# A change to a kernel

A Trainium2 kernel in Tile for eight cores. Each change is traced through the code before it is run; then its result is given, and at the end why.

## The inputs

From the reference program:

~~~python
D_MODEL = 2048
BATCH = 1
SEQ = 512
DEPTH = 1
DEC_BATCH = 1
DEC_SEQ = 256
PAST_LEN = 128
ATTN_HEADS = 16
ATTN_HEAD_DIM = 128
ATTN_WIDTH = ATTN_HEADS * ATTN_HEAD_DIM
DILATED_PATTERNS = ((128, 1), (512, 4), (2048, 16))
N_BUCKETS = 32
BUCKET_MAX_DIST = 1024
SSM_HEADS = 32
SSM_HEAD_DIM = 64
SSM_WIDTH = SSM_HEADS * SSM_HEAD_DIM
SSM_GROUPS = 4
SSM_HEADS_PER_GROUP = SSM_HEADS // SSM_GROUPS
SSM_STATE = 128
CONV_WIDTH = 5
CHUNK = 128
CONV_CH = SSM_WIDTH + 2 * SSM_GROUPS * SSM_STATE
MIX_WIDTH = ATTN_WIDTH + SSM_WIDTH
IN_COLS = 4 * ATTN_WIDTH + SSM_WIDTH + CONV_CH + 2 * SSM_HEADS
EPS = 1e-6
kernel_name = "hybrid_dilated_attn_ssd_encoder"
_drawn_inputs = setup_float32
def setup_float32(seed: int = 0) -> dict:
    key = jax.random.key(0)
    ks = jax.random.split(key, 16)
    f32 = jnp.float32
    dt0 = jnp.exp(jax.random.uniform(ks[8], (DEPTH, SSM_HEADS), f32) * (math.log(0.1) - math.log(0.001))
                  + math.log(0.001))
    dt1 = jnp.exp(jax.random.uniform(ks[9], (DEPTH, SSM_HEADS), f32) * (math.log(0.1) - math.log(0.001))
                  + math.log(0.001))
    return {
        "x_prompt": jax.random.normal(ks[0], (BATCH, SEQ, D_MODEL), f32),
        "x_sample": jax.random.normal(ks[1], (DEC_BATCH, DEC_SEQ, D_MODEL), f32),
        "pre_norm_g": 1.0 + 0.1 * jax.random.normal(ks[2], (DEPTH, D_MODEL), f32),
        "w_in": jax.random.normal(ks[3], (DEPTH, D_MODEL, IN_COLS), f32) * D_MODEL ** -0.5,
        "rel_bias_table": 0.5 * jax.random.normal(ks[4], (N_BUCKETS, ATTN_HEADS), f32),
        "attn_norm_g": 1.0 + 0.1 * jax.random.normal(ks[5], (DEPTH, ATTN_WIDTH), f32),
        "conv_w": jax.random.normal(ks[6], (DEPTH, CONV_WIDTH, CONV_CH), f32) * CONV_WIDTH ** -0.5,
        "conv_b": 0.02 * jax.random.normal(ks[7], (DEPTH, CONV_CH), f32),
        "dt_bias_fwd": dt0 + jnp.log(-jnp.expm1(-dt0)),
        "dt_bias_bwd": dt1 + jnp.log(-jnp.expm1(-dt1)),
        "a_log_fwd": jnp.log(jax.random.uniform(ks[10], (DEPTH, SSM_HEADS), f32, 1.0, 16.0)),
        "a_log_bwd": jnp.log(jax.random.uniform(ks[11], (DEPTH, SSM_HEADS), f32, 1.0, 16.0)),
        "d_skip": 1.0 + 0.1 * jax.random.normal(ks[12], (DEPTH, SSM_HEADS), f32),
        "ssm_norm_g": 1.0 + 0.1 * jax.random.normal(ks[13], (DEPTH, SSM_WIDTH), f32),
        "w_out": jax.random.normal(ks[14], (DEPTH, MIX_WIDTH, D_MODEL), f32) * MIX_WIDTH ** -0.5,
        "post_norm_g": 1.0 + 0.1 * jax.random.normal(ks[15], (DEPTH, D_MODEL), f32),
    }
def setup_float32(seed=0):
    import zlib
    import numpy as np
    out = dict(_drawn_inputs(seed))
    spreads = {}
    factors = {'conv_b': 2.956}
    for name, (base, spread) in spreads.items():
        noise = np.random.default_rng([zlib.crc32(name.encode()), seed]).standard_normal(out[name].shape)
        drawn = base * np.exp(spread * noise) if base else spread * noise
        out[name] = __import__('jax').numpy.asarray(drawn.astype(out[name].dtype))
    for name, factor in factors.items():
        out[name] = (out[name] * factor).astype(out[name].dtype)
    return out
def setup_inputs():
    return {k: jnp.asarray(v).astype(jnp.bfloat16) for k, v in setup_float32(0).items()}
~~~

## The kernel

This version passes the check below. Parts that the changes do not touch are left out, as marked.

~~~python
import contextlib
import math
import numpy as np
import ml_dtypes
import concourse.bass as bass
from concourse import mybir
BF = mybir.dt.bfloat16
F32 = mybir.dt.float32
AF = mybir.ActivationFunctionType
OP = mybir.AluOpType
AX = mybir.AxisListType
G8 = [list(range(8))]
EPS = 1e-6
C8 = ("core_a", "core_b", "hbm")
def input_shard_spec():
    return {
        "rel_bias_table": (None, C8),
        "attn_norm_g": (None, C8),
        "dt_bias_fwd": (None, C8),
        "dt_bias_bwd": (None, C8),
        "a_log_fwd": (None, C8),
        "a_log_bwd": (None, C8),
# ... lines 23 to 27 left out
def _bucket(rel):
    nb, max_exact = 16, 8
    n = np.abs(rel)
    nf = np.maximum(n, 1).astype(np.float32)
    large = max_exact + (
        np.log(nf / np.float32(max_exact)).astype(np.float32)
        / np.float32(math.log(1024 / max_exact)) * np.float32(nb - max_exact)
    ).astype(np.int32)
    large = np.minimum(large, nb - 1)
    return np.where(rel > 0, nb, 0) + np.where(n < max_exact, n, large)
# ... lines 38 to 54 left out
def kernel(tc, ins, outs):
    nc = tc.nc
    with tc.manual_schedule():
        _body(tc, nc, ins, outs)
def _body(tc, nc, ins, outs):
# ... lines 60 to 64 left out
    scr = nc.dram_tensor("bias_scr", [2, 128, 1024], F32)
    SC = 1.0 / math.sqrt(128.0)
# ... lines 67 to 70 left out
    with contextlib.ExitStack() as st:
# ... lines 72 to 74 left out
        pj = st.enter_context(tc.psum_pool(name="pj", bufs=3))
        ptr = st.enter_context(tc.psum_pool(name="ptr", bufs=2))
        pe_ = st.enter_context(tc.psum_pool(name="pe", bufs=2))
        py = st.enter_context(tc.psum_pool(name="py", bufs=1))
        wps_stack = contextlib.ExitStack()
        wps = wps_stack.enter_context(tc.sbuf_pool(name="ssmw", bufs=2))
        x96 = cp.tile([128, 2048], BF, name="x96", tag="b4a")[0:96, :]
        sync.dma_start(out=x96[0:64, :], in_=xp[0, bass.ds(pid * 64, 64), :])
        sync.dma_start(out=x96[64:96, :], in_=xs_in[0, bass.ds(pid * 32, 32), :])
        mats = cp.tile([128, 6, 128], BF, name="mats")
        ident = mats[:, 0, :]
        prow = cp.tile([16, 128], BF, name="prow")
        tabb = cp.tile([35, 2], BF, name="tabb")
        oneh = cp.tile([35, 1024], BF, name="oneh")
        act.dma_start(out=ident, in_=mats_d[:, 0, :])
        act.dma_start(out=prow[:], in_=ins["pre_norm_g"][0].rearrange("(k p) -> k p", p=128))
        warm = wps.tile([128, 512], BF, name="warm", bufs=1)
        dve.memset(warm[:], 0.0)
        wact = cp.tile([1, 2], F32, name="wact")
        dve.memset(wact[:], 0.0)
        act.activation(wact[:, 0:1], wact[:, 1:2], AF.Sqrt)
        w_bc = cp.tile([128, 16, 128], BF, name="w_bc")
        def w_tile(name):
            return cp.tile([128, 16, 264], BF, name=name, tag="w256", bufs=3)
        def load_w(name, off):
            t = w_tile(name)[:, :, 0:256]
            for h in range(2):
                sync.dma_start(out=t[:, h * 8:(h + 1) * 8, :], in_=wsrc[:, h * 8:(h + 1) * 8, bass.ds(off, 256)])
            return t
        bv = w_tile("bvt")[:].rearrange("p a b -> p (a b)")[:, 0:4096].bitcast(F32).rearrange("p (h c) -> p h c", h=2)
        w_xs = w_tile("w_xs")[:, :, 0:256]
        def load_bcxs(k0, k1):
            hs = slice(k0, k1)
            sync.dma_start(out=w_bc[:, hs, :], in_=wsrc[:, hs, bass.ds(pid * 128 + 12288, 128)])
            sync.dma_start(out=w_xs[:, hs, :], in_=wsrc[:, hs, bass.ds(pid * 256 + 10240, 256)])
        load_bcxs(0, 4)
        qrow = cp.tile([22, 128], BF, name="qrow")
        def load_rows():
            cw, cb = ins["conv_w"], ins["conv_b"]
            sync.dma_start(out=qrow[0:10, :], in_=cw[0, :, bass.ds(pid * 256, 256)])
            sync.dma_start(out=qrow[10:15, :], in_=cw[0, :, bass.ds(pid * 128 + 2048, 128)])
            sync.dma_start(out=qrow[15:17, :], in_=cb[:, bass.ds(pid * 256, 256)])
            sync.dma_start(out=qrow[17:18, :], in_=cb[:, bass.ds(pid * 128 + 2048, 128)])
            sync.dma_start(out=qrow[18:20, :], in_=ins["attn_norm_g"][0].rearrange("(k p) -> k p", p=128))
            sync.dma_start(out=qrow[20:22, :], in_=ins["ssm_norm_g"][0].rearrange("(k p) -> k p", p=128))
        mhalf = cp.tile([128, 25], F32, name="mhalf")
        pool.memset(mhalf[:, 0:24], -0.5)
        pool.memset(mhalf[:, 24:25], EPS)
        tz = wps.tile([128, 6, 256], BF, name="tz", bufs=1)
        u = [wps.tile([128, 776], BF, name=f"u{i}", bufs=1) for i in range(3)]
# ... lines 125 to 131 left out
        ones32 = cp.tile([96, 128], F32, name="ones32")
        pool.memset(ones32[:], 1.0)
        wps_ = py.tile([128, 512], F32, name="warmps", tag="y")
        def warm_pe(n, w=512):
            for _ in range(n):
                pe.matmul(wps_[:, 0:w], lhsT=warm[:, 128:256], rhs=warm[:, 0:w], start=True, stop=True)
        warm_pe(6)
        gpre = cp.tile([128, 16], BF, name="gpre")
        tpg = ptr.tile([128, 8, 128], BF, name="tp", tag="tp")
        pe.transpose(tpg[:, 0, 0:16], prow[:], ident[0:16, 0:16])
        dve.tensor_copy(out=gpre[:], in_=tpg[:, 0, 0:16])
        hloc = cp.tile([128, 16, 96], BF, name="hloc", tag="b3")
        CH = ((0, 2), (2, 2), (4, 4), (8, 4), (12, 4))
        hTp = [hp.tile([128, n, 8, 64], BF, name=f"hTp{c}", offset=k0 * 1536) for c, (k0, n) in enumerate(CH)]
        hTs = [hp.tile([128, n, 8, 32], BF, name=f"hTs{c}", offset=k0 * 1536 + n * 1024) for c, (k0, n) in enumerate(CH)]
        where = {k: (c, k - k0) for c, (k0, n) in enumerate(CH) for k in range(k0, k0 + n)}
        r_p = cp.tile([128, 8, 64], F32, name="r_p")
        r_s = cp.tile([128, 8, 32], F32, name="r_s")
        with tc.collective(replica_groups=G8, shared_outs=[t[:] for t in hTp + hTs], sems=len(CH)) as cc:
            incs = []
            for c, (k0, nk) in enumerate(CH):
                tp = ptr.tile([128, 8, 128], BF, name="tp", tag="tp")
                for k in range(nk):
                    pe.transpose(tp[:, k, 0:96], x96[:, (k0 + k) * 128:(k0 + k + 1) * 128], ident[0:96, 0:96])
                dve.tensor_tensor(out=hloc[:, k0:k0 + nk, :], in0=tp[:, 0:nk, 0:96],
                                  in1=gpre[:, k0:k0 + nk].unsqueeze(2).broadcast_to([128, nk, 96]), op=OP.mult)
                if c in (1, 2, 3):
                    k1 = CH[c + 1][0]
# ... lines 160 to 162 left out
                r = cc.sems[c]
                n = cc.remote_dma_broadcast_einops(hTp[c][:], hloc[:, k0:k0 + nk, 0:64], remote_sem=r, repeat="R p k t -> S p k R t")
                n += cc.remote_dma_broadcast_einops(hTs[c][:], hloc[:, k0:k0 + nk, 64:96], remote_sem=r, repeat="R p k t -> S p k R t")
                incs.append(n)
            load_rows()
            ss = cp.tile([96, 2], F32, name="ssx")
            for j in range(2):
                act.activation(tz[0:96, 0:4, :].rearrange("p a b -> p (a b)"), x96[:, j * 1024:j * 1024 + 1024], AF.Square, accum_out=ss[:, j:j + 1])
            rx = cp.tile([96, 2], F32, name="rx")
# ... lines 172 to 174 left out
            rdiag = cp.tile([96, 96], F32, name="rdiag")
            dve.tensor_scalar(out=rdiag[:], in0=ident[0:96, 0:96], scalar1=rx[:, 1:2], scalar2=None, op0=OP.mult)
            def bias_mm(h):
                for i in range(2):
                    psv = ptr.tile([128, 512], F32, name="psv", tag="tp")
                    pe.matmul(psv[:], lhsT=tabb[:, h:h + 1].broadcast_to([35, 128]), rhs=oneh[:, i * 512:(i + 1) * 512], start=True, stop=True)
                    act.copy(bv[:, h, i * 512:(i + 1) * 512], psv[:])
            bias_mm(0)
            warm_pe(9)
            act.activation(wact[:, 0:1], wact[:, 1:2], AF.Exp)
            r_loc = cp.tile([128, 96], F32, name="r_loc")
            def row_norms():
                psr = ptr.tile([128, 512], F32, name="psr", tag="tp")
                pe.matmul(psr[:, 0:96], lhsT=ones32[:], rhs=rdiag[:], start=True, stop=True)
                dve.tensor_copy(out=r_loc[:], in_=psr[:, 0:96])
# ... lines 190 to 197 left out
        def h_prompt(k):
            return hTp[where[k][0]][:, where[k][1]].rearrange("p r t -> p (r t)")
        def h_sample(k):
            return hTs[where[k][0]][:, where[k][1]].rearrange("p r t -> p (r t)")
        def h_tok(k, t):
            if t < 4:
                return h_prompt(k)[:, t * 128:(t + 1) * 128]
            return h_sample(k)[:, (t - 4) * 128:(t - 3) * 128]
        cwf = cp.tile([128, 18], F32, name="cwf")
        gatt = cp.tile([128, 4], F32, name="gatt")
        gssm = gatt[:, 2:4]
        pa = [pj.tile([128, 512], F32, name="pa", tag="pj") for _ in range(3)]
        pb = [pe_.tile([128, 512], F32, name="pbe", tag="e") for _ in range(2)] + [py.tile([128, 256], F32, name="pby", tag="y")]
        def cw(i, n):
            j = (17 if n == 5 else 10 + n) if i == 0 else 14 + i if n == 5 else 2 * n + i - 1
            return cwf[:, j:j + 1]
        def evac_u(i):
            for src, (o, n, r_) in zip((pa[i], pb[i]), rT):
                dve.tensor_tensor(out=u[i][:, o + 2 + 4 * (o > 0):o + 2 + 4 * (o > 0) + n], in0=src[:, 0:n], in1=r_, op=OP.mult)
        for c, (k0, nk) in enumerate(CH):
            for i, (w, j) in enumerate(((w_bc, 0), (w_xs, 0), (w_xs, 1))):
                for k in range(k0, k0 + nk):
                    l = w[:, k, j * 128:(j + 1) * 128]
                    pe.matmul(pa[i][:], lhsT=l, rhs=h_prompt(k), start=k == 0, stop=k == 15)
                    pe.matmul(pb[i][:, 0:256], lhsT=l, rhs=h_sample(k), start=k == 0, stop=k == 15)
                if c == 0 and i == 2:
                    bias_mm(1)
                    row_norms()
# ... lines 226 to 233 left out
                    dtb = cp.tile([128, 8], BF, name="dtb")
                    alog = cp.tile([128, 8], BF, name="alog")
                    dsk = cp.tile([128, 4], BF, name="dsk")
# ... lines 237 to 241 left out
                    TB = cp.tile([128, 2, 896], F32, name="TB")
                    for h in range(2):
                        sync.dma_start(out=TB[:, h, :], in_=bass.AP(scr, h * 128 * 1024 + 127, [[1023, 128], [1, 896]]))
                if c == 3 and i == 0:
                    tpq = ptr.tile([128, 8, 128], BF, name="tp", tag="tp")
# ... lines 247 to 249 left out
        rn = cp.tile([128, 2, 6], F32, name="rn")
        rj = cp.tile([128, 128], F32, name="rj", tag="b4a")
        for t in range(6):
            src = rT[0][2][:, t * 128:(t + 1) * 128] if t < 4 else rT[1][2][:, (t - 4) * 128:(t - 3) * 128]
            dve.scalar_tensor_tensor(out=rj[:], in0=src, scalar=1.0, in1=ident, op0=OP.mult, op1=OP.mult, accum_out=rn[:, 0, t:t + 1])
        dve.tensor_scalar(out=rn[:, 1, :], in0=rn[:, 0, :], scalar1=0.5, scalar2=None, op0=OP.mult)
        def conv_split(i, out):
            buf = cp.tile([128, 8, 768], BF, name="cbuf", tag="t12", bufs=2)[:].rearrange("p a b -> p (a b)").bitcast(F32)
            acc, prod = buf[:, 0:772], [buf[:, 772:1544], buf[:, 1544:2316]]
            act.activation(acc, u[i][:, 0:772], AF.Identity, scale=cw(i, 0), bias=cw(i, 5))
            yield
            for n in range(1, 5):
                p_ = prod[n % 2]
                act.activation(p_, u[i][:, n:n + 772], AF.Copy, scale=cw(i, n))
                pool.tensor_tensor(out=acc, in0=acc, in1=p_, op=OP.add)
                yield
            yield from conv_gate(acc, out)
        def conv_gate(acc, out):
            th = wps.tile([128, 772], F32, name="th", bufs=1)
            act.activation(th[:], acc, AF.Tanh)
            yield
            for o, a_, n in ((0, 0, 512), (512, 516, 256)):
                dve.scalar_tensor_tensor(out=out[:, o:o + n], in0=th[:, a_:a_ + n], scalar=1.0, in1=acc[:, a_:a_ + n],
                                         op0=OP.add, op1=OP.mult)
            yield
        def conv_steps(i, out):
            u_ = u[i]
            acc = wps.tile([128, 772], F32, name="acc", bufs=2)
            dve.tensor_scalar(out=acc[:], in0=u_[:, 0:772], scalar1=cw(i, 0), scalar2=cw(i, 5), op0=OP.mult, op1=OP.add)
            yield
            for n in range(1, 5):
                dve.scalar_tensor_tensor(out=acc[:], in0=u_[:, n:n + 772], scalar=cw(i, n), in1=acc[:], op0=OP.mult, op1=OP.add)
                yield
            yield from conv_gate(acc[:], out)
        def steps(gen, n):
            for _ in range(n):
                next(gen)
        dtr = cp.tile([128, 6, 8], F32, name="dtr")
        zg = cp.tile([128, 6, 256], BF, name="zg", tag="s1")
        def zs_tile(t):
            ps = pj.tile([128, 512], F32, name="pz", tag="pj")
            for k in range(16):
                pe.matmul(ps[:, 0:264], lhsT=h_tok(k, t), rhs=w_zs[:, k, :], start=k == 0, stop=k == 15)
            act.activation(tz[:, t, :], ps[:, 0:256], AF.Tanh, scale=rn[:, 1, t:t + 1])
            act.activation(zg[:, t, :], ps[:, 0:256], AF.Copy, scale=rn[:, 1, t:t + 1])
            act.activation(dtr[:, t, :], ps[:, 256:264], AF.Copy, scale=rn[:, 0, t:t + 1])
        bc_loc = wps.tile([128, 768], BF, name="bc_loc", bufs=1)
        xsT = [wps.tile([128, 768], BF, name=f"xsT{j}", bufs=1) for j in range(2)]
        c0, c1, c2 = conv_steps(0, bc_loc), conv_steps(1, xsT[0]), conv_split(2, xsT[1])
        bc_all = cp.tile([128, 8, 768], BF, name="bc_all", tag="t12", bufs=2)
        evac_u(0)
        steps(c0, 1)
        evac_u(2)
        steps(c2, 3)
        zs_tile(0)
        steps(c0, 1)
        evac_u(1)
        for _ in range(3):
            steps(c1, 1)
            steps(c0, 1)
        steps(c2, 1)
        steps(c0, 1)
        steps(c1, 1)
        steps(c0, 1)
        with tc.collective(replica_groups=G8, shared_outs=[bc_all[:]], sems=1) as cc:
            n = cc.remote_dma_broadcast_einops(bc_all[:], bc_loc[:], remote_sem=cc.sems[0], repeat="R p t -> S p R t")
            cc.wait_inc(cc.sems[0], n, acquire=[bc_all[:]])
        zs_tile(1)
        steps(c2, 1)
        steps(c1, 1)
        zs_tile(2)
        steps(c1, 2)
        steps(c2, 2)
        zs_tile(3)
        zs_tile(4)
        zs_tile(5)
        gpost = cp.tile([128, 256], BF, name="gpost")
        sync.dma_start(out=gpost[:], in_=ins["post_norm_g"][0].partition_broadcast(128))
        w_v = load_w("w_v", pid * 256 + 4096)
        w_za = load_w("w_za", pid * 256 + 6144)
        mats32 = cp.tile([128, 6, 128], F32, name="mats32", tag="s2")
        pool.tensor_copy(out=mats32[:], in_=mats[:])
        qT = cp.tile([128, 2, 768], BF, name="qT")
        kT = cp.tile([128, 2, 768], BF, name="kT")
        vn = cp.tile([128, 6, 256], BF, name="vn", tag="s2")
        zga = cp.tile([128, 2, 768], BF, name="zga", tag="b4a")
        done = set()
        P_, S_ = (0, 512, h_prompt, 2), (512, 256, h_sample, 4)
        def proj_units(w, j, name, evac, parts=(P_, S_)):
            for o, n, rhs, step in parts:
                ps = pj.tile([128, 512], F32, name="pq", tag="pj")
                for k in range(16):
                    pe.matmul(ps[:, 0:n], lhsT=w[:, k, j * 128:(j + 1) * 128], rhs=rhs(k), start=k == 0, stop=k == 15)
                    if k % step == step - 1:
                        if k == 15:
                            later = evac(ps, o, n)
                            yield 0.525
                            if callable(later):
                                later()
                        else:
                            yield 0.525
            done.add(name)
        def v_units(t):
            ps = pj.tile([128, 512], F32, name="pz", tag="pj")
            for k in range(16):
                pe.matmul(ps[:, 0:256], lhsT=h_tok(k, t), rhs=w_v[:, k, :], start=k == 0, stop=k == 15)
                if k % 4 == 3:
                    if k == 15:
                        act.activation(vn[:, t, :], ps[:, 0:256], AF.Copy, scale=rn[:, 0, t:t + 1])
                    yield 0.525
            done.add(("v", t))
        def za_evac(h):
            def f(ps, o, n):
                tza = wp.tile([128, 512], BF, name="tza", bufs=1)
                z1 = wp.tile([128, 512], F32, name="z1", bufs=1)
                dve.tensor_tensor(out=z1[:, 0:n], in0=ps[:, 0:n], in1=rT[o > 0][2], op=OP.mult)
                act.activation(tza[:, 0:n], z1[:, 0:n], AF.Tanh, scale=0.5)
                return lambda: dve.scalar_tensor_tensor(out=zga[:, h, o:o + n], in0=tza[:, 0:n], scalar=1.0, in1=z1[:, 0:n],
                                                        op0=OP.add, op1=OP.mult)
            return f
        def scaled(dst, h, c):
            def f(ps, o, n):
                dve.scalar_tensor_tensor(out=dst[:, h, o:o + n], in0=ps[:, 0:n], scalar=c, in1=rT[o > 0][2], op0=OP.mult, op1=OP.mult)
            return f
        def all_units():
            for h in range(2):
                yield from proj_units(w_q, h, ("q", h), scaled(qT, h, SC))
            for h in range(2):
                yield from proj_units(w_k, h, ("k", h), scaled(kT, h, 1.0))
            for t in (4, 5):
                yield from v_units(t)
            for h in range(2):
                yield from proj_units(w_za, h, ("zs", h), za_evac(h), (S_,))
            for t in range(4):
                yield from v_units(t)
            for h in range(2):
                yield from proj_units(w_za, h, ("z", h), za_evac(h), (P_,))
            for t in (4, 5, 0, 1):
                yield from out_ssm_units(t)
        units = all_units()
        def fill(us):
            while us > 0.2:
                c = next(units, None)
                if c is None:
                    return
                us -= c
        def fill_until(name):
            while name not in done:
                if next(units, None) is None:
                    return
        dve.tensor_tensor(out=dtr[:], in0=dtr[:], in1=dtb[:].unsqueeze(1).broadcast_to([128, 6, 8]), op=OP.add)
        dabs = cp.tile([128, 48], F32, name="dabs")
        dtrf = dtr[:].rearrange("p t h -> p (t h)")
        ea = cp.tile([128, 8], F32, name="ea")
# ... lines 404 to 407 left out
        diagD = wps.tile([128, 2, 128], BF, name="diagD", bufs=1)
# ... lines 409 to 411 left out
        dt = cp.tile([128, 6, 8], F32, name="dt")
        dve.scalar_tensor_tensor(out=dt[:].rearrange("p t h -> p (t h)"), in0=dtrf, scalar=0.0, in1=dabs[:], op0=OP.max, op1=OP.add)
        adt = cp.tile([128, 2, 6, 4], F32, name="adt")
# ... lines 415 to 417 left out
        V = {}
        for t in range(6):
            for di in range(2):
                V[di, t] = wps.tile([128, 4, 128], BF, name=f"V{di}", bufs=4)
# ... lines 422 to 425 left out
        BCT = cp.tile([128, 2, 768], BF, name="BCT", tag="m0")
        BT, CT = BCT[:, 0, :], BCT[:, 1, :]
        dve.tensor_copy(out=BT, in_=bc_all[:, bass.ds(grp, 1), :].rearrange("p a t -> p (a t)"))
        dve.tensor_copy(out=CT, in_=bc_all[:, bass.ds(grp + 4, 1), :].rearrange("p a t -> p (a t)"))
        def bch(ap):
            return ap.unsqueeze(2).broadcast_to([128, 4, 64])
        def v4(ap):
            return ap.rearrange("p (h d) -> p h d", h=4)
        Bn = wps.tile([128, 6, 128], BF, name="Bn", bufs=1)
        xn = wps.tile([128, 6, 256], BF, name="xn", bufs=1)
        def nat(t):
            tp = ptr.tile([128, 8, 128], BF, name="tp", tag="tp")
            pe.transpose(tp[:, 0, :], xsT[0][:, t * 128:(t + 1) * 128], ident)
            pe.transpose(tp[:, 1, :], xsT[1][:, t * 128:(t + 1) * 128], ident)
            pe.transpose(tp[:, 2, :], BT[:, t * 128:(t + 1) * 128], ident)
            dve.tensor_copy(out=xn[:, t, :], in_=tp[:, 0:2, :].rearrange("p a b -> p (a b)"))
            act.copy(Bn[:, t, :], tp[:, 2, :])
        psc = py.tile([128, 6, 24], F32, name="psc", tag="y")
# ... lines 444 to 447 left out
        eacd = cp.tile([128, 6, 6, 4], F32, name="eacd")
        act.activation(eacd[:].rearrange("p a t h -> p (a t h)"), psc[:].rearrange("p a b -> p (a b)"), AF.Exp)
        eac, cd = eacd[:, 0:4], eacd[:, 4:6]
        wst = cp.tile([128, 2, 6, 4], F32, name="wst")
        for di in range(2):
            dve.tensor_tensor(out=wst[:, di], in0=dt[:, :, di * 4:di * 4 + 4], in1=eac[:, 1 + 2 * di], op=OP.mult)
        for t in range(6):
            nat(t)
            fill(0.525)
        def zs_gate(t):
            dve.scalar_tensor_tensor(out=zg[:, t, :], in0=tz[:, t, :], scalar=1.0, in1=zg[:, t, :], op0=OP.add, op1=OP.mult)
        prev = {}
        def chain(di, seq):
            def weigh(c):
                xw = wps.tile([128, 256], BF, name="xw", bufs=6)
                dve.tensor_tensor(out=v4(xw[:]), in0=v4(xn[:, c, :]), in1=bch(wst[:, di, c, :]), op=OP.mult)
                return xw
            cur, xw = None, weigh(seq[0])
            yield
            for n, (a_, b_) in enumerate(zip(seq[:-1], seq[1:])):
                pst = pe_.tile([128, 512], F32, name="pst", tag="e")[:, 0:256]
                pe.matmul(pst, lhsT=Bn[:, a_, :], rhs=xw[:], start=True, stop=True)
                if n + 2 < len(seq):
                    xw = weigh(b_)
                pb16 = wps.tile([128, 256], BF, name=f"prev{di}_{b_}", bufs=1)
                if cur is None:
                    act.copy(pb16[:], pst)
                    if len(seq) > 2:
                        cur = wps.tile([128, 256], F32, name="cur", bufs=4)
                        dve.tensor_copy(out=cur[:], in_=pst)
                else:
                    nxt = wps.tile([128, 256], F32, name="cur", bufs=4)
                    dve.tensor_tensor(out=v4(nxt[:]), in0=v4(cur[:]), in1=bch(cd[:, di, a_, :]), op=OP.mult)
                    dve.tensor_tensor(out=nxt[:], in0=nxt[:], in1=pst, op=OP.add)
                    act.copy(pb16[:], nxt[:])
                    cur = nxt
                prev[(di, b_)] = pb16
                yield
# ... lines 486 to 495 left out
        yg = cp.tile([128, 6, 256], BF, name="yg", tag="s3")
        sss = cp.tile([128, 6], F32, name="sss")
        mixS = cp.tile([128, 2, 768], BF, name="mixS", tag="b3")
        Mts, xfs = {}, {}
        def ssm_decay(t):
            pse = pe_.tile([128, 512], F32, name="pse", tag="e")
            pe.matmul(pse[:], lhsT=mats[:, 3, :], rhs=V[0, t][:].rearrange("p h l -> p (h l)"), start=True, stop=False)
            pe.matmul(pse[:], lhsT=mats[:, 4, :], rhs=V[1, t][:].rearrange("p h l -> p (h l)"), start=False, stop=True)
            if t + 4 < 6:
                for di in range(2):
                    pool.tensor_tensor(out=V[di, t + 4][:], in0=mats[:, 1 + di, :].unsqueeze(1).broadcast_to([128, 4, 128]),
                                       in1=adt[:, di, t + 4, :].unsqueeze(2).broadcast_to([128, 4, 128]), op=OP.mult)
            psb = pe_.tile([128, 512], F32, name="psb", tag="e")
            pe.matmul(psb[:, 0:128], lhsT=BT[:, t * 128:(t + 1) * 128], rhs=CT[:, t * 128:(t + 1) * 128], start=True, stop=True)
            E_ = wps.tile([128, 4, 128], BF, name="E_")
            act.activation(E_[:].rearrange("p h l -> p (h l)"), pse[:], AF.Exp)
            for di in range(2):
                x_ = wps.tile([128, 256], BF, name=f"xf{di}")
                dve.tensor_tensor(out=v4(x_[:]), in0=v4(xn[:, t, :]), in1=bch(dt[:, t, di * 4:di * 4 + 4]), op=OP.mult)
                xfs[di, t] = x_
            cbs = []
            for di in range(2):
                cbm = wps.tile([128, 128], BF, name=f"cbm{di}")
                dve.tensor_tensor(out=cbm[:], in0=psb[:, 0:128], in1=mats[:, 1 + di, :], op=OP.mult)
                cbs.append(cbm)
            def masks():
                for di in range(2):
                    m_ = wps.tile([128, 4, 128], BF, name=f"Mt{di}")
                    dve.tensor_tensor(out=m_[:], in0=E_[:], in1=cbs[di][:].unsqueeze(1).broadcast_to([128, 4, 128]), op=OP.mult)
                    Mts[di, t] = m_
            return masks
        def ssm_out(t):
            dirs = [di for di in range(2) if (di, t) in prev]
            pso = pe_.tile([128, 512], F32, name="pso", tag="e")
            for di in dirs:
                pe.matmul(pso[:, di * 256:di * 256 + 256], lhsT=CT[:, t * 128:(t + 1) * 128], rhs=prev[(di, t)][:], start=True, stop=True)
            psy = py.tile([128, 256], F32, name="psy", tag="y")
# ... lines 533 to 539 left out
            for di in dirs:
                yo = wps.tile([128, 256], F32, name=f"yo{di}")
# ... lines 542 to 545 left out
            def gate():
                yt = wps.tile([128, 256], F32, name="yt")
                dve.tensor_tensor(out=yt[:], in0=psy[:], in1=ys[0][:], op=OP.add)
                pool.tensor_tensor(out=yg[:, t, :], in0=yt[:], in1=zg[:, t, :], op=OP.mult)
                ysq = wps.tile([128, 256], BF, name="ysq")
                act.activation(ysq[:], yg[:, t, :], AF.Square, accum_out=sss[:, t:t + 1])
            return gate
        def ssm_trans(t):
            tp = ptr.tile([128, 8, 128], BF, name="tp", tag="tp")
            for j in range(2):
                pe.transpose(tp[:, j, :], yg[:, t, j * 128:(j + 1) * 128], ident)
            for j in range(2):
                act.activation(mixS[:, j, t * 128:(t + 1) * 128], tp[:, j, :], AF.Copy, scale=gssm[:, j:j + 1])
        gate = None
        zs_gate(0)
        for t in range(9):
            if 1 <= t < 6:
                zs_gate(t)
            masks = ssm_decay(t) if t < 6 else None
            if gate:
                gate()
                gate = None
            fill(1.05)
            if masks:
                masks()
# ... lines 571 to 575 left out
        mixS_all = [cp.tile([128, 8, 768], BF, name=f"mixS_all{j}", tag="t12", bufs=2) for j in range(2)]
        sss_all = cp.tile([128, 8, 6], F32, name="sss_all")
        with tc.collective(replica_groups=G8, shared_outs=[sss_all[:]] + [t[:] for t in mixS_all], sems=3) as cc:
# ... lines 579 to 581 left out
            for j, (dst, src) in enumerate(parts):
                cc.wait_inc(cc.sems[j], ns[j], acquire=[dst[:]])
        wps_stack.close()
        fp = st.enter_context(tc.sbuf_pool(name="fin", bufs=1))
        def load_wo(i):
            t_ = w_tile(f"w_o{i}")[:, :, 0:256]
            for h in range(2):
                sync.dma_start(out=t_[:, h * 8:h * 8 + 8, :], in_=wosrc[:, i * 16 + h * 8:i * 16 + h * 8 + 8, :])
            return t_
        osb = cp.tile([128, 6, 256], BF, name="osb", tag="s1")
        rg = cp.tile([128, 2, 4, 6], F32, name="rg")
        def group_rms():
            sp = sss_all[:].rearrange("p (g two) t -> p g two t", two=2)
            dve.tensor_tensor(out=rg[:, 0], in0=sp[:, :, 0, :], in1=sp[:, :, 1, :], op=OP.add)
            dve.tensor_scalar(out=rg[:, 0], in0=rg[:, 0], scalar1=1.0 / 512, scalar2=EPS, op0=OP.mult, op1=OP.add)
            pool.tensor_tensor(out=rg[:, 1].rearrange("p g t -> p (g t)"), in0=rg[:, 0].rearrange("p g t -> p (g t)"),
                               in1=mhalf[:, 0:24], op=OP.pow)
        def out_ssm_units(t):
            tmp = fp.tile([128, 256], F32, name="tmp", tag="tmp", bufs=2)
            for g in range(4):
                ps = pj.tile([128, 512], F32, name="pz", tag="pj") if g % 2 == 0 else ptr.tile([128, 512], F32, name="pzt", tag="tp")
                o = ps[:, 0:256]
                for i in range(4):
                    R, j = 2 * g + i // 2, i % 2
                    pe.matmul(o, lhsT=mixS_all[j][:, R, t * 128:(t + 1) * 128], rhs=w_o[1][:, 2 * R + j, :], start=i == 0, stop=i == 3)
                r_ = rg[:, 1, g, t:t + 1]
                if g == 0:
                    act.activation(tmp[:], o, AF.Copy, scale=r_)
                else:
                    dve.scalar_tensor_tensor(out=osb[:, t, :] if g == 3 else tmp[:], in0=o, scalar=r_, in1=tmp[:],
                                             op0=OP.mult, op1=OP.add)
                yield 0.525
            done.add(("s", t))
        def out_ssm(t):
            for _ in out_ssm_units(t):
                pass
        PTp = [cp.tile([128, 4, 512], BF, name=f"PTp{h}") for h in range(2)]
        PTs = [cp.tile([128, 2, 256], BF, name=f"PTs{h}") for h in range(2)]
        def softmax(h, t):
            nk, base, it = (512, 0, t) if t < 4 else (256, 512, t - 4)
            pss = pe_.tile([128, 512], F32, name="pss", tag="e")
            pe.matmul(pss[:, 0:nk], lhsT=qT[:, h, t * 128:(t + 1) * 128], rhs=kT[:, h, base:base + nk], start=True, stop=True)
            sn = wp.tile([128, 512], F32, name="sn", bufs=3)
            nm = wp.tile([128, 3], F32, name="nm", bufs=4)
# ... lines 626 to 628 left out
            pr = wp.tile([128, 512], BF, name="pr", bufs=3)
            act.activation(pr[:, 0:nk], sn[:, 0:nk], AF.Exp, scale=-1.0, bias=nm[:, 0:1], accum_out=nm[:, 1:2])
            def normalize():
                dve.reciprocal(out=nm[:, 2:3], in_=nm[:, 1:2])
                dve.tensor_scalar(out=pr[:, 0:nk], in0=pr[:, 0:nk], scalar1=nm[:, 2:3], scalar2=None, op0=OP.mult)
            def transpose():
                tp = ptr.tile([128, 8, 128], BF, name="tp", tag="tp")
                for jt in range(nk // 128):
                    pe.transpose(tp[:, jt, :], pr[:, jt * 128:(jt + 1) * 128], ident)
                dst = PTp[h] if t < 4 else PTs[h]
                dve.tensor_copy(out=dst[:, :, it * 128:(it + 1) * 128], in_=tp[:, 0:nk // 128, :])
            return normalize, transpose
        gh = cp.tile([128, 2], F32, name="gh")
        dve.tensor_scalar(out=gh[:], in0=gatt[:, 0:2], scalar1=0.5, scalar2=None, op0=OP.mult)
        mixA = cp.tile([128, 2, 768], BF, name="mixA", tag="m0")
        osq = cp.tile([128, 2, 768], BF, name="osq")
        def pv_mm(h, smp):
            po = pj.tile([128, 512], F32, name="po", tag="pj")
            for jt in range(2 if smp else 4):
                pe.matmul(po[:, 0:256] if smp else po[:], lhsT=vn[:, jt + 4 * smp, h * 128:(h + 1) * 128],
                          rhs=(PTs if smp else PTp)[h][:, jt, :], start=jt == 0, stop=jt == 3 - 2 * smp)
            return po
        def pv_gate(h, po, o, c, n):
            dve.scalar_tensor_tensor(out=mixA[:, h, o:o + n], in0=po[:, c:c + n], scalar=gh[:, h:h + 1], in1=zga[:, h, o:o + n],
                                     op0=OP.mult, op1=OP.mult)
        def pv_sq(h, po, o, n):
            act.activation(osq[:, h, o:o + n], po[:, 0:n], AF.Square)
        sso = cp.tile([128, 6], F32, name="sso")
        sso_s = cp.tile([128, 8, 2], F32, name="sso_s")
        sso_p = cp.tile([128, 8, 4], F32, name="sso_p")
        ra = cp.tile([128, 2, 6], F32, name="ra")
        def sumsq(t0, t1):
            psq = py.tile([128, 8], F32, name="psq", tag="y")
            for t in range(t0, t1):
                for h in range(2):
                    pe.matmul(psq[:, t:t + 1], lhsT=osq[:, h, t * 128:(t + 1) * 128], rhs=mats[:, 5, 0:1], start=h == 0, stop=h == 1)
            dve.tensor_copy(out=sso[:, t0:t1], in_=psq[:, t0:t1])
        def attn_rms(src, t0, t1):
            dve.tensor_reduce(out=ra[:, 0, t0:t1], in_=src[:].rearrange("p r t -> p t r"), axis=AX.X, op=OP.add)
            dve.tensor_scalar(out=ra[:, 0, t0:t1], in0=ra[:, 0, t0:t1], scalar1=1.0 / 2048, scalar2=EPS, op0=OP.mult, op1=OP.add)
            pool.tensor_tensor(out=ra[:, 1, t0:t1], in0=ra[:, 0, t0:t1], in1=mhalf[:, 0:t1 - t0], op=OP.pow)
        mA = [hp.tile([128, 8, 2, 256], BF, name=f"mixA_all{i}", offset=i * 8192) for i in range(2)]
        mA.append(fp.tile([128, 8, 2, 256], BF, name="mixA_all2"))
        fill_until(("k", 1))
        w_o = [None, load_wo(1)]
        xo = fp.tile([128, 6, 256], BF, name="xo")
# ... lines 675 to 677 left out
        for t in (2, 3):
            xls[t] = fp.tile([128, 8, 256], BF, name=f"xl{t}")
            sync.dma_start(out=xls[t][:].rearrange("p r c -> p (r c)"), in_=xp[0, t * 128:(t + 1) * 128, :])
        pend = []
        for i, (h, t) in enumerate([(h, t) for t in (4, 5, 0, 1, 2, 3) for h in range(2)]):
# ... lines 683 to 702 left out
            fill(1.05 if i < 5 else 1.575)
            if i == 11:
                attn_rms(sso_s, 4, 6)
            if len(pend) > 2:
                pend.pop(0)[1]()
            if w_o[0] is None and ("v", 3) in done:
                w_o[0] = load_wo(0)
        pend[0][0]()
# ... lines 711 to 718 left out
        with tc.collective(replica_groups=G8, shared_outs=[mA[0][:], mA[1][:], sso_p[:]], sems=3, stream="att1") as cc:
# ... lines 720 to 728 left out
            fill_until(("s", 4))
            sumsq(0, 4)
            ns.append(cc.remote_dma_broadcast_einops(sso_p[:], sso[:, 0:4], remote_sem=cc.sems[2], repeat="R p t -> S p R t"))
            for i, dst in enumerate(mA[0:2] + [sso_p]):
                cc.wait_inc(cc.sems[i], ns[i], acquire=[dst[:]])
        fill_until(("s", 5))
        fa = [fp.tile([128, 8, 256], BF, name=f"fa{t}") for t in range(2)]
        fl = {t: fp.tile([128, 8, 129], F32, name=f"fl{t}") for t in (2, 3)}
        fsm = fp.tile([128, 8, 2, 256], BF, name="fsm")
        sa = [fp.tile([128, 8, 1], F32, name=f"sa{t}") for t in range(2)]
        ssm_ = fp.tile([128, 8, 2], F32, name="ssm")
        dsts = {id_: t for id_, t in enumerate(fa + [fl[2], fl[3], fsm] + sa + [ssm_])}
        with tc.collective(replica_groups=G8, shared_outs=[f[:] for f in dsts.values()], sems=len(dsts), stream="fin") as cc:
            def send(dst, src, pat):
                i_ = next(i_ for i_, t in dsts.items() if t is dst)
                n_ = cc.remote_dma_broadcast_einops(dst[:], src, remote_sem=cc.sems[i_], repeat=f"R p {pat} -> S p R {pat}")
                cc.wait_inc(cc.sems[i_], n_, acquire=[dst[:]])
            pg = {}
            sl = {t: fp.tile([128, 1], F32, name=f"sl{t}") for t in range(2)}
            sls = fp.tile([128, 2], F32, name="sls")
            def out_attn(t):
                ps = pe_.tile([128, 512], F32, name="pzo", tag="e")
                m_, c = mA[t // 2], (t % 2) * 128
                for j in range(2):
                    for R in range(8):
                        pe.matmul(ps[:, 0:256], lhsT=m_[:, R, j, c:c + 128], rhs=w_o[0][:, 2 * R + j, :],
                                  start=R + j == 0, stop=R + j == 8)
                pre = fp.tile([128, 256], F32, name="pre", tag="pre", bufs=2)
                dve.scalar_tensor_tensor(out=pre[:], in0=ps[:, 0:256], scalar=ra[:, 1, t:t + 1], in1=osb[:, t, :],
                                         op0=OP.mult, op1=OP.add)
                psq_ = fp.tile([128, 256], BF, name="presq", tag="presq")
                if t in fl:
                    sb = fp.tile([128, 129], F32, name="sb", tag="sb", bufs=2)
                    act.activation(psq_[:], pre[:], AF.Square, accum_out=sb[:, 128:129])
                    dve.tensor_tensor(out=sb[:, 0:128].bitcast(BF), in0=pre[:], in1=gpost[:], op=OP.mult)
                    send(fl[t], sb[:], "c")
                    return
                act.activation(psq_[:], pre[:], AF.Square, accum_out=sl[t][:] if t < 4 else sls[:, t - 4:t - 3])
                if t < 4:
                    send(sa[t], sl[t][:], "c")
                elif t == 5:
                    send(ssm_, sls[:], "c")
                pg[t] = fp.tile([128, 256], F32, name="pg", tag="pg", bufs=2)
                dve.tensor_tensor(out=pg[t][:], in0=pre[:], in1=gpost[:], op=OP.mult)
            def rms(src, n=1):
                rf = fp.tile([128, 2, 2], F32, name="rf", tag="rf", bufs=3)
                dve.tensor_reduce(out=rf[:, 0, 0:n], in_=src, axis=AX.X, op=OP.add)
                act.activation(rf[:, 0, 0:n], rf[:, 0, 0:n], AF.Sqrt, scale=1.0 / 2048, bias=mhalf[:, 24:25])
                dve.reciprocal(out=rf[:, 1, 0:n], in_=rf[:, 0, 0:n])
                return rf[:, 1, :]
            def finish(t):
                fs = fp.tile([128, 256], BF, name="fs", tag="fs", bufs=2)
                r_ = rms(sa[t][:].rearrange("p r t -> p t r"))
                dve.scalar_tensor_tensor(out=fs[:], in0=pg[t][:], scalar=r_[:, 0:1], in1=xo[:, t, :], op0=OP.mult, op1=OP.add)
                send(fa[t], fs[:], "c")
                sync.dma_start(out=outs[0][0, t * 128:(t + 1) * 128, :], in_=fa[t][:].rearrange("p r c -> p (r c)"))
            def finish_sample():
                fs = fp.tile([128, 2, 256], BF, name="fss")
                r_ = rms(ssm_[:].rearrange("p r t -> p t r"), 2)
                for t in (4, 5):
                    dve.scalar_tensor_tensor(out=fs[:, t - 4, :], in0=pg[t][:], scalar=r_[:, t - 4:t - 3], in1=xo[:, t, :],
                                             op0=OP.mult, op1=OP.add)
                send(fsm, fs[:], "t c")
                for t in range(2):
                    sync.dma_start(out=outs[1][0, t * 128:(t + 1) * 128, :].rearrange("p (r c) -> p r c", r=8), in_=fsm[:, :, t, :])
            def finish_all(t):
                r_ = rms(fl[t][:, :, 128:129].rearrange("p r t -> p t r"))[:, 0:1]
                fb, xl = fl[t][:].bitcast(BF), xls[t]
                sc = fp.tile([128, 5, 256], BF, name="sc", tag="sc", bufs=2)
                dst = outs[0][0, t * 128:(t + 1) * 128, :]
                act.activation(sc[:, 0:2], fb[:, 2:4, 0:256], AF.Copy, scale=r_)
                dve.scalar_tensor_tensor(out=xl[:, 0:2, :], in0=fb[:, 0:2, 0:256], scalar=r_, in1=xl[:, 0:2, :], op0=OP.mult, op1=OP.add)
                act.activation(sc[:, 2:5], fb[:, 5:8, 0:256], AF.Copy, scale=r_)
                dve.tensor_tensor(out=xl[:, 2:4, :], in0=sc[:, 0:2], in1=xl[:, 2:4, :], op=OP.add)
                sync.dma_start(out=dst[:, 0:1024], in_=xl[:, 0:4, :].rearrange("p r c -> p (r c)"))
                dve.scalar_tensor_tensor(out=xl[:, 4:5, :], in0=fb[:, 4:5, 0:256], scalar=r_, in1=xl[:, 4:5, :], op0=OP.mult, op1=OP.add)
                dve.tensor_tensor(out=xl[:, 5:8, :], in0=sc[:, 2:5], in1=xl[:, 5:8, :], op=OP.add)
                sync.dma_start(out=dst[:, 1024:2048], in_=xl[:, 4:8, :].rearrange("p r c -> p (r c)"))
            out_attn(4)
            out_attn(5)
            fill(99)
            attn_rms(sso_p, 0, 4)
            finish_sample()
            out_attn(0)
            out_ssm(2)
            out_attn(1)
            finish(0)
            out_ssm(3)
            finish(1)
            out_attn(2)
            out_attn(3)
            finish_all(2)
            finish_all(3)
~~~

## The check

Each version is built for the chip and then run in the instruction-level simulator with its race detector on. The run must end, and the outputs must be finite and agree with the reference within bounds. A version can fail by a data race, a semaphore race, a deadlock, NaN or inf, wrong values, a read of memory that it has not written, or a refusal by the build. The simulator fills memory that was never written with NaN and refuses most reads of bytes that still belong to an earlier tile. Tile gives a tile its slot at its first write; tiles of one tag take their slots in the order in which the code first writes them, while other ready work may be reordered; a deadlock over slots is found when the kernel is built. The race detector takes semaphore waits and drains, with what follows from them, as order. Queue order serves between TensorE's matmuls and transposes, except in the row-tile case below; on another engine it does not order a compute instruction's write after an earlier compute instruction's read, whatever the distance. It also counts as data races, when nothing orders them, two engines on one PSUM bank and 32-partition quadrant, reads included; two matmuls from different row tiles of one tiling mode into one bank and quadrant; and two Pool instructions in which different Q7 cores both read or both write the same 16 partitions, the cores being counted from each operand's start partition. A wait on an engine's compute instruction covers its earlier compute instructions. Most reads of SBUF or PSUM bytes last written under another tensor's name are refused, padding included.

## Change 1, to the kernel above

~~~diff
--- before.py
+++ after.py
@@ -155,6 +155,7 @@
                     pe.transpose(tp[:, k, 0:96], x96[:, (k0 + k) * 128:(k0 + k + 1) * 128], ident[0:96, 0:96])
                 dve.tensor_tensor(out=hloc[:, k0:k0 + nk, :], in0=tp[:, 0:nk, 0:96],
                                   in1=gpre[:, k0:k0 + nk].unsqueeze(2).broadcast_to([128, nk, 96]), op=OP.mult)
+                warm_pe(2, 256)
                 if c in (1, 2, 3):
                     k1 = CH[c + 1][0]
                     dve.tensor_copy(out=w_bc[0:1, k1:k1 + 1, 0:1], in_=hloc[0:1, k0:k0 + 1, 0:1])
@@ -180,7 +181,7 @@
                     pe.matmul(psv[:], lhsT=tabb[:, h:h + 1].broadcast_to([35, 128]), rhs=oneh[:, i * 512:(i + 1) * 512], start=True, stop=True)
                     act.copy(bv[:, h, i * 512:(i + 1) * 512], psv[:])
             bias_mm(0)
-            warm_pe(9)
+            warm_pe(4, 256)
             act.activation(wact[:, 0:1], wact[:, 1:2], AF.Exp)
             r_loc = cp.tile([128, 96], F32, name="r_loc")
             def row_norms():
@@ -222,6 +223,7 @@
                     pe.matmul(pb[i][:, 0:256], lhsT=l, rhs=h_sample(k), start=k == 0, stop=k == 15)
                 if c == 0 and i == 2:
                     bias_mm(1)
+                if c == 1 and i == 0:
                     row_norms()
                     with tc.collective(replica_groups=G8, shared_outs=[r_p[:], r_s[:]], sems=1, stream="rms") as cc:
                         n = cc.remote_dma_broadcast_einops(r_p[:], r_loc[:, 0:64], remote_sem=cc.sems[0], repeat="R p t -> S p R t")
@@ -255,13 +257,12 @@
         dve.tensor_scalar(out=rn[:, 1, :], in0=rn[:, 0, :], scalar1=0.5, scalar2=None, op0=OP.mult)
         def conv_split(i, out):
             buf = cp.tile([128, 8, 768], BF, name="cbuf", tag="t12", bufs=2)[:].rearrange("p a b -> p (a b)").bitcast(F32)
-            acc, prod = buf[:, 0:772], [buf[:, 772:1544], buf[:, 1544:2316]]
-            act.activation(acc, u[i][:, 0:772], AF.Identity, scale=cw(i, 0), bias=cw(i, 5))
+            acc, prod = buf[:, 0:772], buf[:, 772:1544]
+            pool.tensor_scalar(out=acc, in0=u[i][:, 0:772], scalar1=cw(i, 0), scalar2=cw(i, 5), op0=OP.mult, op1=OP.add)
             yield
             for n in range(1, 5):
-                p_ = prod[n % 2]
-                act.activation(p_, u[i][:, n:n + 772], AF.Copy, scale=cw(i, n))
-                pool.tensor_tensor(out=acc, in0=acc, in1=p_, op=OP.add)
+                pool.tensor_scalar(out=prod, in0=u[i][:, n:n + 772], scalar1=cw(i, n), scalar2=None, op0=OP.mult)
+                pool.tensor_tensor(out=acc, in0=acc, in1=prod, op=OP.add)
                 yield
             yield from conv_gate(acc, out)
         def conv_gate(acc, out):
@@ -307,22 +308,21 @@
         for _ in range(3):
             steps(c1, 1)
             steps(c0, 1)
-        steps(c2, 1)
+        zs_tile(1)
         steps(c0, 1)
+        zs_tile(2)
         steps(c1, 1)
         steps(c0, 1)
         with tc.collective(replica_groups=G8, shared_outs=[bc_all[:]], sems=1) as cc:
             n = cc.remote_dma_broadcast_einops(bc_all[:], bc_loc[:], remote_sem=cc.sems[0], repeat="R p t -> S p R t")
             cc.wait_inc(cc.sems[0], n, acquire=[bc_all[:]])
-        zs_tile(1)
-        steps(c2, 1)
+        steps(c2, 2)
         steps(c1, 1)
-        zs_tile(2)
+        zs_tile(3)
         steps(c1, 2)
-        steps(c2, 2)
-        zs_tile(3)
         zs_tile(4)
         zs_tile(5)
+        steps(c2, 2)
         gpost = cp.tile([128, 256], BF, name="gpost")
         sync.dma_start(out=gpost[:], in_=ins["post_norm_g"][0].partition_broadcast(128))
         w_v = load_w("w_v", pid * 256 + 4096)
@@ -384,8 +384,6 @@
                 yield from v_units(t)
             for h in range(2):
                 yield from proj_units(w_za, h, ("z", h), za_evac(h), (P_,))
-            for t in (4, 5, 0, 1):
-                yield from out_ssm_units(t)
         units = all_units()
         def fill(us):
             while us > 0.2:
@@ -451,11 +449,12 @@
         wst = cp.tile([128, 2, 6, 4], F32, name="wst")
         for di in range(2):
             dve.tensor_tensor(out=wst[:, di], in0=dt[:, :, di * 4:di * 4 + 4], in1=eac[:, 1 + 2 * di], op=OP.mult)
+        def zs_gate(t):
+            dve.scalar_tensor_tensor(out=zg[:, t, :], in0=tz[:, t, :], scalar=1.0, in1=zg[:, t, :], op0=OP.add, op1=OP.mult)
         for t in range(6):
             nat(t)
+            zs_gate(t)
             fill(0.525)
-        def zs_gate(t):
-            dve.scalar_tensor_tensor(out=zg[:, t, :], in0=tz[:, t, :], scalar=1.0, in1=zg[:, t, :], op0=OP.add, op1=OP.mult)
         prev = {}
         def chain(di, seq):
             def weigh(c):
@@ -557,10 +556,7 @@
             for j in range(2):
                 act.activation(mixS[:, j, t * 128:(t + 1) * 128], tp[:, j, :], AF.Copy, scale=gssm[:, j:j + 1])
         gate = None
-        zs_gate(0)
         for t in range(9):
-            if 1 <= t < 6:
-                zs_gate(t)
             masks = ssm_decay(t) if t < 6 else None
             if gate:
                 gate()
@@ -599,7 +595,8 @@
         def out_ssm_units(t):
             tmp = fp.tile([128, 256], F32, name="tmp", tag="tmp", bufs=2)
             for g in range(4):
-                ps = pj.tile([128, 512], F32, name="pz", tag="pj") if g % 2 == 0 else ptr.tile([128, 512], F32, name="pzt", tag="tp")
+                pl, tg = ((pj, "pj"), (ptr, "tp"), (pe_, "e"), (ptr, "tp"))[g]
+                ps = pl.tile([128, 512], F32, name="pz", tag=tg)
                 o = ps[:, 0:256]
                 for i in range(4):
                     R, j = 2 * g + i // 2, i % 2
@@ -636,7 +633,7 @@
                 for jt in range(nk // 128):
                     pe.transpose(tp[:, jt, :], pr[:, jt * 128:(jt + 1) * 128], ident)
                 dst = PTp[h] if t < 4 else PTs[h]
-                dve.tensor_copy(out=dst[:, :, it * 128:(it + 1) * 128], in_=tp[:, 0:nk // 128, :])
+                (act.copy if h and t < 4 else dve.tensor_copy)(out=dst[:, :, it * 128:(it + 1) * 128], in_=tp[:, 0:nk // 128, :])
             return normalize, transpose
         gh = cp.tile([128, 2], F32, name="gh")
         dve.tensor_scalar(out=gh[:], in0=gatt[:, 0:2], scalar1=0.5, scalar2=None, op0=OP.mult)
@@ -700,7 +697,7 @@
                 cc.wait_inc(cc.sems[1], n1, acquire=[sso_s[:]])
                 attS.close()
                 group_rms()
-            fill(1.05 if i < 5 else 1.575)
+            fill(1.05)
             if i == 11:
                 attn_rms(sso_s, 4, 6)
             if len(pend) > 2:
@@ -726,12 +723,12 @@
                                                          repeat="R p j t -> S p R j t"))
             for h in range(2):
                 pv_sq(h, pos[h], 0, 512)
-            fill_until(("s", 4))
+            out_ssm(4)
             sumsq(0, 4)
             ns.append(cc.remote_dma_broadcast_einops(sso_p[:], sso[:, 0:4], remote_sem=cc.sems[2], repeat="R p t -> S p R t"))
             for i, dst in enumerate(mA[0:2] + [sso_p]):
                 cc.wait_inc(cc.sems[i], ns[i], acquire=[dst[:]])
-        fill_until(("s", 5))
+        out_ssm(5)
         fa = [fp.tile([128, 8, 256], BF, name=f"fa{t}") for t in range(2)]
         fl = {t: fp.tile([128, 8, 129], F32, name=f"fl{t}") for t in (2, 3)}
         fsm = fp.tile([128, 8, 2, 256], BF, name="fsm")
@@ -768,7 +765,7 @@
                     send(sa[t], sl[t][:], "c")
                 elif t == 5:
                     send(ssm_, sls[:], "c")
-                pg[t] = fp.tile([128, 256], F32, name="pg", tag="pg", bufs=2)
+                pg[t] = fp.tile([128, 256], F32, name="pg", tag="pg", bufs=4)
                 dve.tensor_tensor(out=pg[t][:], in0=pre[:], in1=gpost[:], op=OP.mult)
             def rms(src, n=1):
                 rf = fp.tile([128, 2, 2], F32, name="rf", tag="rf", bufs=3)
@@ -806,16 +803,17 @@
                 sync.dma_start(out=dst[:, 1024:2048], in_=xl[:, 4:8, :].rearrange("p r c -> p (r c)"))
             out_attn(4)
             out_attn(5)
-            fill(99)
+            out_ssm(0)
             attn_rms(sso_p, 0, 4)
+            out_attn(0)
             finish_sample()
-            out_attn(0)
+            out_ssm(1)
+            finish(0)
+            out_attn(1)
             out_ssm(2)
-            out_attn(1)
-            finish(0)
-            out_ssm(3)
             finish(1)
             out_attn(2)
+            out_ssm(3)
             out_attn(3)
             finish_all(2)
             finish_all(3)
~~~

### Trace

1. Hunks in diff order.
- Chunk loop: adds `warm_pe(2, 256)`, TensorE into `wps_` (`py`, tag "y").
- After `bias_mm(0)`: nine 512-wide warm matmuls become four 256-wide ones.
- `row_norms()` and the "rms" collective move from `c == 0 and i == 2` to `c == 1 and i == 0`.
- `conv_split`: ScalarE multiplies become `pool.tensor_scalar`; `prod` becomes one buffer.
- Conv/zs section: `zs_tile(1..5)` and the `c2`, `c1`, `c0` steps are reordered.
- `all_units`: the four `out_ssm_units` are dropped.
- `zs_gate` moves into the `nat` loop.
- `out_ssm_units`: PSUM pools by g become pj, ptr, pe_, ptr.
- Softmax transpose: head 1 prompt evacuation goes to `act.copy`.
- Softmax loop: `fill(1.05)` always.
- "att1" and after: `out_ssm(4)`, `out_ssm(5)` called directly.
- `pg` gets bufs=4; the final order of `out_ssm`, `out_attn`, `finish` changes.

2. Does a warm matmul collide with a live PSUM tile? `wps_` is a [128, 512] fp32 tile, one 2 KiB bank, in the single slot of tag "y". The next "y" tile is `pby`, whose first write is the `pb[2]` matmul in the later CH loop. The last warm write is `warm_pe(4, 256)`, before that loop, so `wps_` is finished first. No other engine touches the bank. `warm[:, 0:256]` and `warm[:, 128:256]` were set by `dve.memset(warm[:], 0.0)`. Each matmul has start and stop, so no sum depends on it.

3. Is `r_p` needed before the moved collective? `row_norms` reads `ones32` and `rdiag`, both made before the loop, and writes `r_loc`. The body of the `with` after its first send is left out; it presumably waits and makes `rT`, and is not guessed at. The printed readers of `rT` are `evac_u` and the `rn` loop, all after the CH loop. The trip c = 1, i = 0 occurs once, after c = 0, i = 2, so `bias_mm(1)` still precedes it. `psr` takes a "tp" slot after the two `psv` tiles, and TensorE and DVE issue in the same sequence as the writing. All cores run the same order.

4. Is `pool.tensor_scalar` legal, and are its bytes written? Input `u[2]` is bf16 in SBUF, output fp32 in SBUF, scalars `cw(2, 0)` and `cw(2, 5)` are [128, 1] columns of fp32 `cwf`. Neither operand is in PSUM, which GpSimd cannot reach. For i = 2, `cw` gives j = 1 for n = 0 and j = 16 for n = 5, inside 18 columns. `acc` is columns 0..771 and `prod` 772..1543 of 3072 fp32 columns; both are written in full before being read.

5. Can the single `prod` be overwritten early? Trip n = 1 writes `prod`, then `tensor_tensor` reads `prod` and updates `acc`; n = 2 rewrites `prod`. The Trainium skill's GPSIMD page warns that consecutive Pool instructions do not form a barrier between Q7 cores, but each core keeps its own 16 partitions, and every operand here starts at partition 0. Dependencies on `prod` and `acc` are tracked by Tile through tile accesses, which puts the semaphores in. Last trip n = 4 reads `u[:, 4:776]`, exactly the width 776. Arithmetic equals the old form.

6. Are the generators stepped the right number of times? `conv_steps` yields 1 + 4 + 2 = 7, `conv_split` likewise. `c0`: 1, 1, 3, 1, 1 = 7. `c1`: 3, 1, 1, 2 = 7. `c2`: 3, 2, 2 = 7. None runs past its end, and every gate is issued.

7. Does `th` (bufs=1) interleave? `c0` writes it at its sixth step and reads it at its seventh, with only `zs_tile(2)` and the fourth `c1` step between. `c1` does both in `steps(c1, 2)`, `c2` both in the final `steps(c2, 2)`. Each user ends before the next begins. `bc_loc` is complete at the seventh `c0` step, before the bc collective; `xsT[1]` is complete before `nat`.

8. Do earlier `zs_tile` calls meet a slot cycle? Tag "pj" has three slots, held by the `pa` tiles. `evac_u(0)`, `evac_u(2)` precede `zs_tile(0)` and `evac_u(1)` precedes `zs_tile(1)`, so the slots are freed by DVE work already issued. Tiles 1 and 2 read `rn`, made earlier, and `w_zs`, which tile 0 already needs. Tiles 0 to 5 each run once.

9. `zs_gate(t)` in the `nat` loop reads `tz[:, t]` and `zg[:, t]`, both written by `zs_tile(t)`; t = 0..5 is covered once. The later reader is `gate` on Pool, reached afterwards.

10. Does the smaller unit list leave something unfinished? After ("k", 1) the list has 8 + 8 + 16 + 16 = 48 units. After `fill_until(("k", 1))` the generator stands at least at the first of them. `fill(1.05)` takes two, so twelve trips give 24; ("v", 3) needs 33 resumptions. Would `w_o[0]` then stay None? Counted from one, the old fills alone give 1 + 10 + 21 = 32, also short by one, so the left-out lines or earlier fills must advance the generator or load `w_o[0]` in the passing version. How far they advance is not printed, nor are lines 711 to 718, so the question remains open and is not evidence of a fault by itself.

11. With the generator ending at ("z", 1), does `done.add` still run? `fill_until` calls `next`, which resumes past the last yield, adds the name, and returns None; the loop ends. The callable from `za_evac` also runs on that resumption.

12. `out_ssm(4)` needs `w_o[1]`, `mixS_all`, `rg` and `osb`. `load_wo(1)`, the mixS waits and `group_rms()` are all in earlier code. Its new `pe_` tile shares tag "e" with `pss`, whose readers were issued in the softmax loop; `pos` holds two of three "pj" slots and `pv_sq` precedes it. Each group runs start at i = 0, stop at i = 3 in its own bank. No cycle appears.

13. `act.copy(out=..., in_=...)` reads bf16 from a PSUM bank and writes SBUF bf16, which ScalarE may do. Destination and source are both [128, 4, 128] for the prompt. `softmax` is partly left out, but this operand pair is printed.

14. Final order: `out_ssm(0)` precedes `out_attn(0)`, 1 before 1, 2 before 2, 3 before 3; 4 and 5 were done earlier. `attn_rms(sso_p, 0, 4)` writes `ra[:, 1, 0:4]` before `out_attn(0)`. `pg` tiles are 4, 5, 0, 1; with two slots `out_attn(0)` before `finish_sample` would need the slot of 4 with its reader later in DVE order, a cycle, but bufs=4 closes it. The extra cost is 2 × 1 KiB in `fp`; the total cannot be formed. `rf` (3) cycles only after its readers are issued, and `fs` (2) has only two tiles.

15. Weighing: no printed line produces a fault. The riskiest access is `pg[0]` written before `finish_sample` reads `pg[4]`; `bufs=4` closes it. The remaining doubt is the unit count for `w_o[0]`, which rests on unseen lines. The forecast is a pass.

Verdict before the run: it passes the check (chance of passing: 82 in 100).

### Result

The version passed the check.

## Why change 1 passed

A near version deadlocked:

~~~text
concourse.bass_interp.DeadlockException: Deadlock detected!
Tile pg_1857 (needed by I-1858, InstTensorTensor from kernel.py::769) is waiting for a slot of tag 'pg' (without tag= or offset=, a tile's tag is its name) of pool 'fin' (bufs=2); all of that tag's slots are held by pg_1779, pg_1804.
Tile pz_1936 (needed by I-1937, InstMatmult from kernel.py::603) is waiting for a slot of tag 'tp' of pool 'ptr' (bufs=2); all of that tag's slots are held by pz_1877, pz_1889.
If the tiles on a line above must be live at the same time, raise bufs= for their tag or give some of them another tag.
[cut]
~~~

From that version to this one:

~~~diff
--- before.py
+++ after.py
@@ -766,5 +766,5 @@
                 elif t == 5:
                     send(ssm_, sls[:], "c")
-                pg[t] = fp.tile([128, 256], F32, name="pg", tag="pg", bufs=2)
+                pg[t] = fp.tile([128, 256], F32, name="pg", tag="pg", bufs=4)
                 dve.tensor_tensor(out=pg[t][:], in0=pre[:], in1=gpost[:], op=OP.mult)
             def rms(src, n=1):
~~~

The tightest place is the tag "pg" in pool "fin". The new tail runs `out_attn(4)`, `out_attn(5)`, `out_ssm(0)`, `out_attn(0)`, and only then `finish_sample()`. Tiles `pg[4]` and `pg[5]` are read last inside `finish_sample`, so when `out_attn(0)` writes `pg[0]`, three tiles of the tag are live.

With `bufs=2`, the near version's message says so directly: `pg_1857`, needed by I-1858, an InstTensorTensor, waits while `pg_1779` and `pg_1804` hold both slots. Tiles of one tag are first written in code order, which is t = 4, 5, 0, 1, so the waiting tile is that of t = 0 and the holders are those of t = 4 and 5. The multiply into `pg[t]` comes before the `scalar_tensor_tensor` reads that would free a slot, both on DVE, whose order `tc.manual_schedule()` fixes as written, so the build finds a deadlock. The second waiting line, `pz_1936` on tag "tp", is likely a consequence further down the tail; the cut message does not show the chain.

The only differing line is `bufs=4`. Four `pg` tiles are ever made, for t = 4, 5, 0 and 1, because `out_attn(2)` and `out_attn(3)` return at `if t in fl:`. Each therefore has its own slot and no write waits. The old order needed two: `finish_sample()` stood before `out_attn(0)`. The rule, that a write waits for a free slot of its tag, comes from the check's text and the message.

On a chip. No chip run of this version is shown, and a pass in the simulator leaves that open.

The trace in hindsight. Step 14 decided it: it named `pg[0]` ahead of the reads of `pg[4]`, and the near version's message confirms that cycle.

Step 10's count starts from one unit, but fills before the softmax loop had already carried the generator further. `fill` loops while `us > 0.2`, so 1.575 with units of 0.525 gives three, and from a start of one the old loop would reach 1 + 5 × 2 + 7 × 3 = 32 of 33. From the same start the new loop would reach 1 + 12 × 2 = 25, short by eight, which the word "also" in that step hides. `out_attn` indexes `w_o[0]`, so the pass shows that it was loaded; the load under `if w_o[0] is None and ("v", 3) in done` is printed, some of the earlier fills that lead to it are not.

Step 3 is wrong that `evac_u` and the `rn` loop are the only printed readers of `rT`: `za_evac` and `scaled` read it too. They also run after the CH loop, so its conclusion stands.

Steps 3, 10, 12 and 13 rest partly on left-out lines.

To carry over. When a tail is reordered so that a tile is written before an older tile of its tag is last read, count the tiles of that tag live at once against `bufs`.
